# A change to a kernel

A Trainium2 kernel in raw Bass. Each change is traced through the code before it is run; then its result is given, and at the end why.

## The inputs

From the reference program:

~~~python
D_MODEL = 1024
BATCH = 1
SEQ = 1024
DEPTH = 1
DEC_BATCH = 8
DEC_SEQ = 16
PAST_LEN = 1024
CHUNK = 64
Q_BLOCK = 2 * CHUNK
N_HEADS = 16
HEAD_DIM = D_MODEL // N_HEADS
ATT_W = N_HEADS * HEAD_DIM
D_RNN = D_MODEL
RNN_BLOCKS = 16
RNN_BW = D_RNN // RNN_BLOCKS
CONV_W = 4
RG_C = 8.0
D_FF = ((8 * D_MODEL // 3 + 255) // 256) * 256
N_BRANCH = 2
N_MOD = 9
MACARON_W = 0.5
EPS = 1e-6
FGT_BIAS_INIT = 3.0
IN_COLS = 2 * D_RNN + 3 * ATT_W + N_HEADS + N_BRANCH * D_MODEL
IN_SPLITS = (D_RNN, 2 * D_RNN, 2 * D_RNN + ATT_W, 2 * D_RNN + 2 * ATT_W, 2 * D_RNN + 3 * ATT_W, 2 * D_RNN + 3 * ATT_W + N_HEADS, 2 * D_RNN + 3 * ATT_W + N_HEADS + D_MODEL)
kernel_name = 'hybrid_rglru_fox_macaron_stream_step'
~~~

The reference program's inputs, by name, type and shape:

~~~text
x_prompt: float32 [1, 1024, 1024]
x_sample: float32 [8, 16, 1024]
cache_k: float32 [1, 8, 1024, 16, 64]
cache_v: float32 [1, 8, 1024, 16, 64]
cache_logf: float32 [1, 8, 1024, 16]
state_conv: float32 [1, 8, 3, 1024]
state_rglru: float32 [1, 8, 1024]
c_prompt: float32 [1, 1024]
c_sample: float32 [8, 1024]
w_ada: float32 [1, 1024, 9216]
b_ada: float32 [1, 9216]
ffn1_norm: float32 [1, 1024]
ffn1_w1: float32 [1, 1024, 2816]
ffn1_w3: float32 [1, 1024, 2816]
ffn1_w2: float32 [1, 2816, 1024]
mix_norm: float32 [1, 1024]
w_in: float32 [1, 1024, 7184]
b_fgt: float32 [1, 16]
conv_w: float32 [1, 4, 1024]
conv_b: float32 [1, 1024]
rg_wa: float32 [1, 16, 64, 64]
rg_ba: float32 [1, 1024]
rg_wx: float32 [1, 16, 64, 64]
rg_bx: float32 [1, 1024]
rg_lam: float32 [1, 1024]
w_br_rnn: float32 [1, 1024, 1024]
w_br_att: float32 [1, 1024, 1024]
w_out: float32 [1, 1024, 1024]
ffn2_norm: float32 [1, 1024]
ffn2_w1: float32 [1, 1024, 2816]
ffn2_w3: float32 [1, 1024, 2816]
ffn2_w2: float32 [1, 2816, 1024]
final_norm: float32 [1024]
w_ada_f: float32 [1024, 2048]
b_ada_f: float32 [2048]
~~~

## The kernel

This version passes the check below. Parts that the changes do not touch are left out, as marked.

~~~python
import numpy as np
from contextlib import ExitStack
import concourse.bass as bass
from concourse import mybir
F32 = mybir.dt.float32
F32R = mybir.dt.float32r
ALU = mybir.AluOpType
ACT = mybir.ActivationFunctionType
D = 1024
TP, SB, ST = 1024, 8, 16
TS = SB * ST
T = TP + TS
PAST = 1024
H, HD = 16, 64
KT = D // 128
CH = 384
# ... lines 17 to 33 left out
def program(nc, ctx, a, o):
# ... lines 35 to 54 left out
    def sem(name):
        name, _ = LATER.get(name, (name, 0))
        if name not in S:
            S[name] = ctx.enter_context(nc.semaphore(name))
        return S[name]
    psum = ctx.enter_context(nc.psum_tensor("psum", [128, 8 * 512], F32))
    ps = [psum[:, 512 * n:512 * n + 512] for n in range(8)]
# ... lines 62 to 183 left out
    NEWK = PAST // 128
# ... lines 185 to 223 left out
    ou = [sb(patf, f"ou{n}", [128, TP]) for n in range(2)]
# ... lines 225 to 229 left out
    before = 16 * TP + 2 * 8 * HD + 3 * 16 + 128
# ... lines 231 to 282 left out
    def mm3(eng, out, whi, wlo, ahi, alo, first, last, opens=None):
# ... lines 284 to 286 left out
        eng.matmul(out, whi, alo, start=False, stop=False)
        return eng.matmul(out, wlo, ahi, start=False, stop=last)
# ... lines 289 to 376 left out
    def setup_scalar(eng):
        eng.sem_inc(sem("proj_free"), 6)
        eng.sem_inc(sem("tok_moved"), 2)
        eng.sem_inc(sem("ri_moved"), 2)
        for n in range(2):
            eng.sem_inc(sem(f"tok_stored{n}"), 16)
            eng.sem_inc(sem(f"st_stored{n}"), 16)
            eng.sem_inc(sem(f"a_stored{n}"), 16)
# ... lines 385 to 414 left out
    def setup_gpsimd(eng):
        eng.sem_inc(sem("w_lo_done"), CREDIT)
# ... lines 417 to 420 left out
        eng.affine_select(out=ident[:], in_=ident[:], compare_op=ALU.not_equal, fill=1.0, base=0,
                          pattern=[[-1, 128]], channel_multiplier=1).then_inc(sem("const"), 1)
# ... lines 423 to 425 left out
        eng.affine_select(out=mask_f[:], in_=mask_f[:], compare_op=ALU.is_ge, fill=MASKED, base=0,
                          pattern=[[-1, 128]], channel_multiplier=1).then_inc(sem("const"), 1)
# ... lines 428 to 433 left out
        eng.affine_select(out=mask_f[0:ST, :].rearrange("p (h q) -> p h q", q=ST),
                          in_=mask_f[0:ST, :].rearrange("p (h q) -> p h q", q=ST), compare_op=ALU.not_equal,
                          fill=1.0, base=0, pattern=[[0, 8], [-1, ST]], channel_multiplier=1).then_inc(sem("const"), 1)
# ... lines 437 to 449 left out
    def setup_tensor(eng):
        eng.sem_inc(sem("w_used"), CREDIT - 1)
        eng.sem_inc(sem("x_turned"), CREDIT)
        eng.sem_inc(sem("pa_s"), 16)
# ... lines 454 to 522 left out
    def setup_vector(eng):
        eng.sem_inc(sem("x_moved"), CREDIT)
        eng.sem_inc(sem("y_free"), CREDIT)
# ... lines 526 to 602 left out
        eng.activation(stats(n, c), stats(n, c), ACT.Sqrt, scale=1.0 / D, bias=eps_col[:]).then_inc(sem("rms_ready"), 1)
# ... lines 604 to 663 left out
        last = eng.reciprocal(bank, bank)
# ... lines 665 to 748 left out
    def wait_product(eng, f, p, w, j, s, first=False):
# ... lines 750 to 755 left out
    def wait_taken(eng, f, p, w, j, s, first=False):
# ... lines 757 to 767 left out
    def wait_step(eng, f, p, w, name, s, first=False):
# ... lines 769 to 790 left out
    def left_sum(eng, f, p, w, j, first=False):
# ... lines 792 to 800 left out
    def left_hi(eng, f, p, w, j, first=False):
# ... lines 802 to 849 left out
    def up_tensor(eng, f):
        def plain(n):
# ... lines 852 to 861 left out
            for which, bank in ((0, 2 * (n % 2)), (1, 2 * (n % 2) + 1)):
# ... lines 863 to 865 left out
                for k in range(KT):
                    opens = sem("w_used") if (n, which, k) == (0, 0, 0) else None
                    done = mm3(eng, ps[bank][:, 0:CH], whi[k], wlo[k], acts_hi[:, k, tokens_of(c)],
                               acts_lo[:, k, tokens_of(c)], k == 0, k == KT - 1, opens)
                if (n, which) == (5, 0):
                    done.then_inc(sem("w_used"), 1)
                if f == 1 and (n, which) == (0, 0):
                    norm_sum(eng, 2, 2)
            done.then_inc(sem("a_full"), 1)
        def product(p, w, j, s, first=False):
# ... lines 876 to 941 left out
        def keep(p, w, j, s, first=False):
# ... lines 943 to 946 left out
        def gate(p, j, s, first=False):
# ... lines 948 to 985 left out
        keep(0, 0, M1, 0, first=True)
        left_hi(eng, f, 0, 0, A22, first=True)
        keep(0, 0, M5, 0, first=True)
        gate(0, M2, 0, first=True)
        right_split_hi(eng, f, 1, T1)
        right_split_hi(eng, f, 1, T3)
        gate(0, M7, 0, first=True)
        right_split_hi(eng, f, 1, T2)
        right_split_hi(eng, f, 1, T4)
        gate(0, M3, 0, first=True)
        gate(0, M4, 0, first=True)
        keep(0, 0, M1, 1, first=True)
        left_hi(eng, f, 0, 1, A11)
        gate(0, M2, 1, first=True)
        left_hi(eng, f, 0, 1, A12)
        keep(0, 0, M5, 1, first=True)
        left_hi(eng, f, 0, 1, S1)
        left_hi(eng, f, 0, 1, S2)
        gate(0, M7, 1, first=True)
        left_hi(eng, f, 0, 1, S3)
        gate(0, M3, 1, first=True)
        left_hi(eng, f, 0, 1, S4)
        gate(0, M4, 1, first=True)
# ... lines 1009 to 1039 left out
        def out(p, w, j, s, other, first=False):
# ... lines 1041 to 1051 left out
        def c11(p, w, s, first=False):
# ... lines 1053 to 1055 left out
        def sum_u(p, w, s, first=False):
            wait_product(eng, f, p, w, M6, s, first)
            eng.tensor_tensor(m1[s][:], product_in(M6, s, first), m1[s][:], ALU.add).then_inc(sem("up_moved"), 1)
        def sum_v(p, w, s, first=False):
# ... lines 1060 to 1062 left out
        def sum_w(p, w, s, first=False):
            wait_product(eng, f, p, w, M7, s, first)
            eng.tensor_tensor(m1[s][:], product_in(M7, s, first), m1[s][:], ALU.add).then_inc(sem("up_step"), 1)
        def c22(p, w, s, first=False):
            wait_step(eng, f, p, w, "V", s, first)
            out(p, w, M7, s, m5[s][:], first)
        def c12(p, w, s, first=False):
            wait_product(eng, f, p, w, M3, s, first)
            out(p, w, M3, s, m5[s][:], first)
        def c21(p, w, s, first=False):
# ... lines 1073 to 1128 left out
        left_sum(eng, f, 0, 0, S1, first=True)
        left_sum(eng, f, 0, 0, S2, first=True)
# ... lines 1131 to 1138 left out
        left_sum(eng, f, 0, 0, S3, first=True)
        left_sum(eng, f, 0, 0, S4, first=True)
        right_split_lo(eng, f, 0, T4)
        c11(0, 0, 0, first=True)
        right_sum(eng, f, 1, T3)
        right_sum(eng, f, 1, T1)
        sum_u(0, 0, 0, first=True)
        right_sum(eng, f, 1, T2)
        sum_v(0, 0, 0, first=True)
        sum_w(0, 0, 0, first=True)
        c22(0, 0, 0, first=True)
        right_sum(eng, f, 1, T4)
        c12(0, 0, 0, first=True)
        right_split_lo(eng, f, 1, T1)
        c21(0, 0, 0, first=True)
        right_split_lo(eng, f, 1, T2)
        c11(0, 0, 1, first=True)
        left_sum(eng, f, 0, 1, S1)
        sum_u(0, 0, 1, first=True)
        sum_v(0, 0, 1, first=True)
        left_sum(eng, f, 0, 1, S2)
        sum_w(0, 0, 1, first=True)
        c22(0, 0, 1, first=True)
        left_sum(eng, f, 0, 1, S3)
        c12(0, 0, 1, first=True)
        left_sum(eng, f, 0, 1, S4)
        c21(0, 0, 1, first=True)
# ... lines 1166 to 1265 left out
    def load_down(eng, f, i, raw, p=None):
# ... lines 1267 to 1635 left out
    def add_gated(eng, bank, xt, d, c, gate, done, step):
# ... lines 1637 to 1642 left out
        last = eng.scalar_tensor_tensor(xt[:, d, t0:t0 + cp], bank[:, 0:cp], mods[:, gate, d, 0:1],
                                        xt[:, d, t0:t0 + cp], ALU.mult, ALU.add)
# ... lines 1645 to 1648 left out
        last.then_inc(sem(done), 1)
# ... lines 1650 to 1799 left out
        def body(i, first, last=False):
# ... lines 1801 to 1904 left out
    class Steps:
        def __init__(self, eng, name, base):
            self.eng, self.sem, self.base, self.n = eng, sem(name), base, 0
        def done(self, instruction):
# ... lines 1909 to 1913 left out
    def proj_vector(eng):
        eng.sem_inc(sem("rnn_done"), 2)
# ... lines 1916 to 1929 left out
        def body(i, first):
# ... lines 1931 to 1933 left out
            for t in range(2):
# ... lines 1935 to 1937 left out
                s.done(eng.memset(xpad[t][:, 0:PAD], 0.0))
# ... lines 1939 to 1941 left out
                s.done(eng.tensor_copy(xs_[:, :, 0:PAD], cs[:, :, :, ds(tile, 1)].rearrange("p s j n -> p s (j n)")))
                s.settle()
                for j in range(CONV_W):
                    w = channel(G_CONVW + KT * j, t)
                    for out, src in ((xc[t][:, 0:TP], xpad[t][:, j:j + TP]), (out_s, xs_[:, :, j:j + ST])):
                        if j == 0:
                            s.done(eng.tensor_scalar(out, src, w, channel(G_CONVB, t), ALU.mult, ALU.add))
                        else:
                            s.done(eng.scalar_tensor_tensor(out, src, w, out, ALU.mult, ALU.add))
# ... lines 1951 to 1956 left out
            for t in range(2):
# ... lines 1958 to 1960 left out
                s.done(eng.tensor_tensor(it[t][:], it[t][:], xc[t][:], ALU.mult))
                s.settle()
                s.done(eng.tensor_scalar(xc[t][:], rt[t][:], 1.0, None, ALU.add))
                s.settle()
                s.done(eng.reciprocal(xc[t][:], xc[t][:]))
                s.done(eng.tensor_scalar(rt[t][:], rt[t][:], -1.0, 1.0, ALU.mult, ALU.add))
                s.settle()
                s.done(eng.tensor_tensor(root, root, xc[t][:], ALU.mult))
                s.done(eng.tensor_tensor(rt[t][:], rt[t][:], xc[t][:], ALU.mult))
                s.settle()
                s.done(eng.tensor_tensor(it[t][:], it[t][:], root, ALU.mult))
                first_a, first_u = rt[t][:, TP:T:ST], it[t][:, TP:T:ST]
                s.done(eng.tensor_tensor(tmp8[t][:], first_a, h0[:].rearrange("p (s n) -> p s n", s=SB)[:, :, ds(tile, 1)].rearrange("p s n -> p (s n)"), ALU.mult))
                s.settle()
                s.done(eng.tensor_tensor(first_u, first_u, tmp8[t][:], ALU.add))
                s.done(eng.memset(first_a, 0.0))
                s.settle()
                s.done(eng.tensor_tensor_scan(xc[t][:], rt[t][:], it[t][:], 0.0, ALU.mult, ALU.add))
# ... lines 1979 to 1988 left out
    SLOTS = 12
# ... lines 1990 to 2070 left out
    def mix_tensor(eng):
# ... lines 2072 to 2106 left out
        def turn_probs(v, blocks):
            eng.wait_ge(sem("sa_exp"), v + 1)
            for kb in blocks:
                n = 128 if kb < NEWK else ST
                last = eng.transpose(psum[0:n, base + 128 * kb:base + 128 * kb + 128], sp[:, 128 * kb:128 * kb + n], ident[:])
            last.then_inc(sem("sa_pt"), 1)
        def weighted(v):
# ... lines 2114 to 2117 left out
            for kb in range(NEWK + 1):
                for p in range(4):
                    probs, val = ((spT[:, kb, 32 * p:32 * p + 32], vc[:, kb, 128 * p:128 * p + 128]) if kb < NEWK else
                                  (spT[0:ST, kb, 32 * p:32 * p + 32], vn[:, 128 * p:128 * p + 128]))
                    last = eng.matmul(psum[32 * p:32 * p + 32, base + 1280:base + 1408], probs, val,
                                      start=(kb == 0), stop=(kb == NEWK), skip_group_check=True)
# ... lines 2124 to 2127 left out
        def piece(i, s, first, last):
            u, b, g, at = unit_of(i, s)
            keys = s < WINDOWS * SLOTS
            done = not (first and s < SLOTS)
# ... lines 2132 to 2135 left out
            if done and at == 4:
                turn_probs(u - 1, (0, 1, 2, 3, 8))
            if done and at == 5:
# ... lines 2139 to 2143 left out
            if done and at == 7:
                weighted(u - 1)
            if done and at == 9:
# ... lines 2147 to 2152 left out
        def body(i, first=False, last=False):
# ... lines 2154 to 2175 left out
        body(0, first=True)
# ... lines 2177 to 2179 left out
    def mix_scalar(eng):
        def piece(i, s, first, last):
            u, b, g, at = unit_of(i, s)
            keys = s < WINDOWS * SLOTS
            done = not (first and s < SLOTS)
# ... lines 2185 to 2190 left out
            if done and at == 1:
# ... lines 2192 to 2194 left out
            if done and at == 4:
# ... lines 2196 to 2199 left out
            if done and at == 5:
# ... lines 2201 to 2203 left out
        def body(i, first=False, last=False):
# ... lines 2205 to 2226 left out
        body(0, first=True)
# ... lines 2228 to 2242 left out
        def body(i, first=False):
# ... lines 2244 to 2256 left out
        body(0, first=True)
        with eng.Fori(1, N_IT) as i:
            body(i)
    def mix_vector(eng):
# ... lines 2261 to 2264 left out
        def piece(i, s, first, last):
            u, b, g, at = unit_of(i, s)
            keys = s < WINDOWS * SLOTS
            done = not (first and s < SLOTS)
# ... lines 2269 to 2275 left out
            if done and at == 4:
# ... lines 2277 to 2281 left out
            if done and at == 8:
# ... lines 2283 to 2288 left out
            if done and at == 10:
                output(i, s // SLOTS - 1, u)
# ... lines 2291 to 2297 left out
        def output(i, w, u):
            b, g = i * 2 + w // 2, w % 2
            eng.wait_ge(sem("sa_o_turned"), u)
            out = psum[:, base + 1408:base + 1536].rearrange("p (k n) -> p k n", k=4)
            for half in range(2):
                rows = slice(64 * half, 64 * half + 64)
                last = eng.tensor_copy(att_s[rows, 4 * g:4 * g + 4, ds(b * ST, ST)], out[rows, :, ST * half:ST * half + ST])
            last.then_inc(sem("sa_out"), 1)
        def body(i, first=False, last=False):
# ... lines 2307 to 2310 left out
        body(0, first=True)
# ... lines 2312 to 2332 left out
            if j == 1:
                eng.wait_ge(sem("a_lo"), NC)
                head_loads(eng, 0, 0)
                head_bias(eng, 0, 0)
                head_values(eng, 0, 0)
            if j == 2:
                merge_loads_ahead(eng)
            for t in range(2):
                out(j, t)
                if j < 3:
                    gate_in(j + 1, t)
        eng.wait_ge(sem("state_out_ready"), 2)
        cp = o["conv_prompt"][0, 0]
        cs = o["conv_sample"][0].rearrange("s j d -> (s j) d")
        for dst, r0, r1 in ((cp, 0, 3), (cs, 3, 27), (o["rglru_prompt"][0], 27, 28), (o["rglru_sample"][0], 28, 36)):
            eng.dma_start(dst, state_out[r0:r1, :]).then_inc(sem("states_stored"), 16)
        eng.dma_start(shift_dram, state_out[64:64 + NSEQ, :]).then_inc(sem("states_stored"), 16)
    def brr_tensor(eng):
        for j in range(4):
            for n in range(6):
                t, c = n // 3, n % 3
                q = 6 * j + n
                if j == 0:
                    if n < 4:
                        eng.wait_ge(sem("proj_free"), G_BRR - 4 + n + 1 + 6)
                    if t == 0:
                        eng.wait_ge(sem("a_lo"), c + 1)
                else:
                    eng.wait_ge(sem("br_free"), q - 6 + 1)
                if n == 0:
                    wait_block(eng, B_BRR + j)
                whi, wlo = wcols(PAIR_SLOTS[j % 2][2], t)
                for k in range(KT):
                    last = mm3(eng, ps[n][:, 0:CH], whi[k], wlo[k], acts_hi[:, k, tokens_of(c)],
                               acts_lo[:, k, tokens_of(c)], k == 0, k == KT - 1,
                               sem("w_used") if (n, k) == (0, 0) else None)
                last.then_inc(sem("br_full"), 1)
            if j == 1:
                eng.wait_ge(sem("states_ready"), 2 * N_IT)
                eng.wait_ge(sem("sa_out"), UNITS)
                mods_ready(eng, 3)
                for half in range(2):
                    for k in range(4):
                        eng.transpose(ps[6 + half][0:36, 128 * k:128 * k + 128], states[:, 4 * half + k, :], ident[:])
                        last = eng.matmul(ps[6 + half][64:64 + NSEQ, 128 * k:128 * k + 128],
                                          mods[:, NORM_MODS[3][0], 4 * half + k, :], ident[:], start=True, stop=True)
                last.then_inc(sem("state_rows_turned"), 1)
    def brr_scalar(eng):
        for j in range(1, 4):
            split_hi(eng, B_BRR + j, PAIR_SLOTS[j % 2], BRR_RAWS[j % 2] + j // 2)
        eng.wait_ge(sem("state_rows_turned"), 1)
        for half in range(2):
            cols_ = slice(512 * half, 512 * half + 512)
            eng.activation(state_out[0:36, cols_], ps[6 + half][0:36, :], ACT.Copy)
            eng.activation(state_out[64:64 + NSEQ, cols_], ps[6 + half][64:64 + NSEQ, :],
                           ACT.Copy).then_inc(sem("state_out_ready"), 1)
    def brr_gpsimd(eng):
        for j in range(1, 4):
            split_lo(eng, B_BRR + j, PAIR_SLOTS[j % 2])
    def brr_vector(eng):
        for c in range(NC):
            eng.wait_ge(sem("a_hi"), c + 1)
            eng.tensor_tensor(acts_lo[:, :, tokens_of(c)], a_stage[c][:],
                              acts_hi[:, :, tokens_of(c)].bitcast(F32), ALU.subtract).then_inc(sem("a_lo"), 1)
        for j in range(4):
            for n in range(6):
                t, c = n // 3, n % 3
                eng.wait_ge(sem("br_full"), 6 * j + n + 1)
                if c == 0:
                    eng.wait_ge(sem(f"gate_loaded{t}"), 16 * (j + 1))
                eng.tensor_tensor(st[t][:, tokens_of(c)], ps[n][:, 0:CH], st[t][:, tokens_of(c)], ALU.mult).then_inc(sem("br_free"), 1)
    PAIRS = H // 2
    STEPS = 16
    QUARTERS = 8
    UNITS_BEFORE = (0, 1, 2, 3, 4, 6, 8, 10)
    HEAD_UNITS = 12
    vs_ = [v[:].rearrange("p (k n) -> p k n", n=128) for v in vs]
    pT_hi = [w[:].rearrange("p (k n) -> p k n", n=256) for w in w_hi[0:2]]
    pT_lo = [w[:].rearrange("p (k n) -> p k n", n=256) for w in w_lo[0:2]]
    def units_of(i, k):
# ... lines 2413 to 2419 stand in the diff
        v_rows = o["v_prompt"][0, 0].rearrange("(m p) h d -> p m (h d)", p=128)
        eng.dma_start(vh[hh][:], v_rows[:, :, ds(hd * 64, 64)]).then_inc(sem(f"vh_loaded{hh}"), 16)
    def head_loads(eng, i, ahead):
        for half in range(2):
            rows = slice(64 * half, 64 * half + 64)
            eng.dma_start(kf[rows, :], k_dram[ds(i * 128 + ahead * 64, 64), 0:TP]).then_inc(sem("kq_loaded"), 16)
            eng.dma_start(qf[rows, :], q_dram[ds(i * 128 + ahead * 64, 64), 0:TP]).then_inc(sem("kq_loaded"), 16)
    def att_sync(eng):
        for t in range(2):
            eng.wait_ge(sem(f"z1_stored{t}"), 64)
        eng.wait_ge(sem("states_stored"), 80)
        def keys_values(i, hh, ahead):
            hd = i * 2 + hh + ahead
            eng.wait_ge(sem("pa_split"), hd - 1 + 2)
            head_loads(eng, i, hh + ahead)
            if ahead == 2:
                eng.wait_ge(sem("v_split"), 2 * hd - 2)
            head_values(eng, hd, (hh + ahead) % 2)
        def store_inverse(i, hh):
            hd = i * 2 + hh
            eng.wait_ge(sem("rec_moved"), hd + 1)
            eng.dma_start(rec_dram[ds(hd, 1), :].rearrange("o (q p) -> q (o p)", p=128), rec_rows[:]).then_inc(sem("rec_stored"), 16)
        def load_inverse(i, hh):
            hd = i * 2 + hh
            rows = slice(64 * hh, 64 * hh + 64)
            eng.wait_ge(sem("a_lo"), NC + 1)
            eng.wait_ge(sem("pair_scaled"), i + 1)
            eng.wait_ge(sem("rec_stored"), hd * 16 + 16 + 32)
            eng.dma_start(rb[rows, :], rec_dram[ds(hd, 1), :].to_broadcast([64, TP])).then_inc(sem("rb_loaded"), 16)
        def move_low(i, hh):
            rows = slice(64 * hh, 64 * hh + 64)
            other = slice(64 - 64 * hh, 128 - 64 * hh)
            eng.wait_ge(sem("pair_split"), i + 1)
            eng.wait_ge(sem("pa_o"), i * 8 + 4 * hh + 4 + 2)
            eng.dma_start(lw[rows, :], ou[hh][other, :]).then_inc(sem(f"lw_loaded{hh}"), 16)
        def body(i, first=False, last=False):
            for hh in range(2):
                hd = i * 2 + hh
                if first and hh == 0:
                    keys_values(i, 0, 1)
                if not (last and hh == 1):
                    eng.wait_ge(sem("pa_max"), i * 16 + 8 * hh + 16)
                    head_bias(eng, hd + 1, 1 - hh)
                prev = (i if hh else i - 1, 1 - hh)
                if not (first and hh == 0):
                    store_inverse(*prev)
                    move_low(*prev)
                    load_inverse(*prev)
                if not last:
                    keys_values(i, hh, 2)
        body(0, first=True)
        with eng.Fori(1, PAIRS - 1) as i:
            body(i)
        body(PAIRS - 1, last=True)
        store_inverse(PAIRS - 1, 1)
        move_low(PAIRS - 1, 1)
        load_inverse(PAIRS - 1, 1)
    def att_tensor(eng):
        def scores(i, k):
            hh, qi = k // 8, k % 8
            keys = 128 * (qi + 1)
            if qi == 0:
                eng.wait_ge(sem("pa_split"), i * 2 + hh + 2)
            eng.wait_ge(sem("pa_max"), i * 16 + k - 2 + 1 + 16)
            lhs = q_hl[hh][:, 128 * qi:128 * qi + 128]
            for c0 in range(0, keys, 512):
                c1 = min(c0 + 512, keys)
                out = psum[:, 1024 * (k % 2) + c0:1024 * (k % 2) + c1]
                eng.matmul(out, lhs, k_hi[hh][:, c0:c1], start=True, stop=False)
                last = eng.matmul(out, lhs, k_lo[hh][:, c0:c1], start=False, stop=c1 < keys)
            last = eng.matmul(psum[:, 1024 * (k % 2) + keys - 128:1024 * (k % 2) + keys], ident_r[:], causal_r[:],
                              start=False, stop=True)
            last.then_inc(sem("pa_s"), 1)
# ... lines 2493 to 2499 stand in the diff
                for kb in range(k0, k1):
                    last = eng.transpose(ps[bank_of(k, n)][:, 128 * (kb - k0):128 * (kb - k0) + 128],
                                         pr[k % 4][:, 128 * kb:128 * kb + 128], ident[:])
                last.then_inc(sem("pa_t"), 1)
        def values(i, q, low):
            j, hh = q % 4, q // 4
            done = i * 2 * HEAD_UNITS + (HEAD_UNITS * hh + (UNITS_BEFORE + (HEAD_UNITS,))[2 * j + 2])
# ... lines 2507 to 2521 stand in the diff
            for k in range(STEPS):
                if k + 2 < STEPS:
                    scores(i, k + 2)
                elif not last:
                    scores(i + 1, k + 2 - STEPS)
                turn(i, k, first)
                if k >= 2:
                    values(i, (k - 2) // 2, k % 2 == 1)
                elif not first:
                    values(i - 1, QUARTERS - 1, k == 1)
        eng.wait_ge(sem("br_free"), 20)
        scores(0, 0)
        eng.wait_ge(sem("br_free"), 22)
        scores(0, 1)
        eng.wait_ge(sem("br_free"), 24)
        eng.wait_ge(sem("state_out_ready"), 2)
        body(0, first=True)
        with eng.Fori(1, PAIRS - 1) as i:
            body(i)
        body(PAIRS - 1, last=True)
# ... lines 2542 to 2548 stand in the diff
        eng.wait_ge(sem("pa_s"), hd * 8 + 8)
        eng.activation(k_hi[hh][:], kf[:], ACT.Copy)
        eng.activation(q_hl[hh][:], qf[:], ACT.Copy).then_inc(sem("pa_hi"), 1)
    def att_scalar(eng):
        eng.wait_ge(sem("br_full"), 24)
        eng.activation(acts_hi[:, :, TP:T], att_s[:], ACT.Copy).then_inc(sem("a_hi"), 1)
        def exp(i, k):
            hh, qi = k // 8, k % 8
            keys = 128 * (qi + 1)
            if qi == 0:
                eng.wait_ge(sem("pa_rec"), i * 2 + hh - 1 + 2)
            eng.wait_ge(sem("pa_max"), i * 16 + k + 1 + 16)
            eng.activation(pr[k % 4][:, 0:keys], pr[k % 4][:, 0:keys], ACT.Exp, bias=stat[:, k % 4, 0:1], scale=-1.0,
                           accum_out=ssum[:, hh, qi:qi + 1]).then_inc(sem("pa_exp"), 1)
        def body(i, first=False, last=False):
            if first:
                exp(i, 0)
            for k in range(STEPS):
                if k + 1 < STEPS:
                    exp(i, k + 1)
                elif not last:
                    exp(i + 1, 0)
                hh, qi = k // 8, k % 8
                q = k // 2
                for n, (e, k0, k1) in enumerate(units_of(i, k)):
                    eng.wait_ge(sem("pa_t"), e + 1)
                    if not (first and q < 2):
                        eng.wait_ge(sem("pa_vh"), i * 8 + q - 1)
                    eng.activation(pT_hi[q % 2][:, k0:k1, 128 * (qi % 2):128 * (qi % 2) + 128],
                                   ps[bank_of(k, n)][:, 0:128 * (k1 - k0)].rearrange("p (k n) -> p k n", n=128),
                                   ACT.Copy).then_inc(sem("pa_h"), 1)
                if k == 1:
                    split_head_hi(eng, i, i * 2 + 1, 1)
                if k == 9 and not last:
                    split_head_hi(eng, i, i * 2 + 2, 0)
                if k == 13 and last:
                    eng.wait_ge(sem("v_split"), 4 * PAIRS)
                    eng.wait_ge(sem("pa_s"), 16 * PAIRS + 16)
                    split_hi(eng, B_BRA, BRA_FIRST_SLOT, BRA_RAWS[0])
        body(0, first=True)
        with eng.Fori(1, PAIRS - 1) as i:
            body(i)
        body(PAIRS - 1, last=True)
        last = PAIRS - 1
        eng.wait_ge(sem("pair_scaled"), PAIRS + 1)
        eng.activation(acts_hi[:, last, 0:TP], lw[:], ACT.Copy).then_inc(sem("pair_hi"), 1)
    def split_head_lo(eng, hd, hh):
        eng.wait_ge(sem("pa_hi"), hd + 1)
        eng.tensor_tensor(k_lo[hh][:], kf[:], k_hi[hh][:].bitcast(F32), ALU.subtract).then_inc(sem("pa_k_lo"), 1)
        eng.wait_ge(sem("pa_k_lo"), hd + 1)
        low = slice(64, 128)
        eng.tensor_tensor(q_hl[hh][low, :], qf[low, :], q_hl[hh][low, :].bitcast(F32), ALU.subtract).then_inc(sem("pa_split"), 1)
        eng.wait_ge(sem("pa_split"), hd + 2)
    def split_values(eng, i, hd, hh, first=False):
        main, rest = slice(64 * hh, 64 * hh + 64), slice(64 - 64 * hh, 128 - 64 * hh)
        eng.wait_ge(sem(f"vh_loaded{hh}"), i * 16 + 16)
        if not first:
            eng.wait_ge(sem("pa_vl"), hd * 4 - 4)
        eng.tensor_tensor(vs_[hh][:, :, main], vh[hh][:], ones[:, 0:HD].unsqueeze(1).to_broadcast([128, TP // 128, HD]), ALU.mult).then_inc(sem("v_split"), 1)
        eng.wait_ge(sem("v_split"), 2 * hd + 1)
        eng.tensor_tensor(vs_[hh][:, :, rest], vh[hh][:], vs_[hh][:, :, main].bitcast(F32), ALU.subtract).then_inc(sem("v_split"), 1)
    def add_low(eng, i, hh):
        hd = i * 2 + hh
        rows = slice(64 * hh, 64 * hh + 64)
        eng.wait_ge(sem(f"lw_loaded{hh}"), i * 16 + 16)
        return eng.tensor_tensor(lw[rows, :], ou[hh][rows, :], lw[rows, :], ALU.add).then_inc(sem("pair_added"), 1)
    def scale_pair(eng, i):
        eng.wait_ge(sem("pair_added"), i * 2 + 2)
        eng.wait_ge(sem("rb_loaded"), i * 32 + 32)
        eng.tensor_tensor(lw[:], lw[:], rb[:], ALU.mult).then_inc(sem("pair_scaled"), 1)
        eng.wait_ge(sem("pair_scaled"), i + 2)
    def att_gpsimd(eng):
        eng.sem_inc(sem("pair_scaled"), 1)
        eng.sem_inc(sem("pair_split"), 1)
        eng.sem_inc(sem("pa_split"), 1)
        split_head_lo(eng, 0, 0)
        split_values(eng, 0, 0, 0, first=True)
        eng.wait_ge(sem("a_hi"), NC + 1)
        eng.wait_ge(sem("v_split"), 2)
        eng.tensor_tensor(acts_lo[:, :, TP:T], att_s[:], acts_hi[:, :, TP:T].bitcast(F32), ALU.subtract).then_inc(sem("a_lo"), 1)
        def pair(i):
            scale_pair(eng, i)
            hi = acts_hi[:, ds(i, 1), 0:TP].rearrange("p o t -> p (o t)")
            lo = acts_lo[:, ds(i, 1), 0:TP].rearrange("p o t -> p (o t)")
            eng.tensor_copy(hi, lw[:]).then_inc(sem("pair_hi"), 1)
            eng.wait_ge(sem("pair_hi"), i + 1)
            eng.tensor_tensor(lo, lw[:], hi.bitcast(F32), ALU.subtract).then_inc(sem("pair_split"), 1)
        def body(i, first=False, last=False):
            split_head_lo(eng, i * 2 + 1, 1)
            split_values(eng, i, i * 2 + 1, 1, first=first)
            if not first:
                eng.wait_ge(sem("v_split"), i * 4 + 4)
                add_low(eng, i - 1, 1)
                pair(i - 1)
                eng.wait_ge(sem("pair_split"), i + 1)
            if not last:
                split_head_lo(eng, i * 2 + 2, 0)
                split_values(eng, i + 1, i * 2 + 2, 0)
            if not last:
                eng.wait_ge(sem("v_split"), i * 4 + 6)
            add_low(eng, i, 0)
            if not last:
                eng.wait_ge(sem("pair_added"), i * 2 + 1)
        body(0, first=True)
        with eng.Fori(1, PAIRS - 1) as i:
            body(i)
        body(PAIRS - 1, last=True)
# ... lines 2656 to 2662 stand in the diff
        eng.wait_ge(sem("states_stored"), 80)
        def maxima(i, k):
            hh, qi = k // 8, k % 8
            keys = 128 * (qi + 1)
            eng.wait_ge(sem("pa_s"), i * 16 + k + 1 + 16)
            if qi == 0:
                eng.wait_ge(sem(f"kbias_loaded{hh}"), i * 16 + 16)
            eng.memset(wait_marks[:, k % 4:k % 4 + 1], 0.0)
            eng.tensor_tensor_reduce(pr[k % 4][:, 0:keys], psum[:, 1024 * (k % 2):1024 * (k % 2) + keys],
                                     kbias[hh][:, 0:keys], 1.0, 3e38, ALU.add, ALU.min, stat[:, k % 4, 0:1]).then_inc(sem("pa_max"), 1)
        def rec_out(hd, bank):
            eng.wait_ge(sem("rec_stored"), hd * 16 + 32)
            eng.tensor_copy(rec_rows[:], bank[0:8, 384:512]).then_inc(sem("rec_moved"), 1)
        def lows(i, k, first):
            qi, q = k % 8, k // 2
            for n, (e, k0, k1) in enumerate(units_of(i, k)):
                eng.wait_ge(sem("pa_h"), e + 1)
                if not (first and q < 2):
                    eng.wait_ge(sem("pa_vl"), i * 8 + q - 1)
                if k == 10 or (k == 2 and not first):
                    rec_out(i * 2 + k // 10 - 1, ps[bank_of(k, n)])
                cols_ = slice(128 * (qi % 2), 128 * (qi % 2) + 128)
                eng.tensor_tensor(pT_lo[q % 2][:, k0:k1, cols_],
                                  ps[bank_of(k, n)][:, 0:128 * (k1 - k0)].rearrange("p (k n) -> p k n", n=128),
                                  pT_hi[q % 2][:, k0:k1, cols_].bitcast(F32), ALU.subtract).then_inc(sem("pa_l"), 1)
        def output(i, q, first=False):
            hh, j = q // 4, q % 4
# ... lines 2690 to 2711 stand in the diff
                    inverse(i - 1, 1)
        maxima(0, 0)
        maxima(0, 1)
        body(0, first=True)
        with eng.Fori(1, PAIRS - 1) as i:
            body(i)
        body(PAIRS - 1, last=True)
        last = PAIRS - 1
        inverse(last, 1)
        eng.wait_ge(sem("state_rows_turned"), 2)
        rec_out(2 * PAIRS - 1, ps[4])
        output(last, 6)
        output(last, 7)
        add_low(eng, last, 1)
        scale_pair(eng, last)
        eng.wait_ge(sem("pair_hi"), PAIRS)
        eng.tensor_tensor(acts_lo[:, last, 0:TP], lw[:], acts_hi[:, last, 0:TP].bitcast(F32), ALU.subtract).then_inc(sem("pair_split"), 1)
    def pair_block(name):
        w = kview(a[name][0])
        return lambda j: w[:, :, 256 * j:256 * j + 256]
    def merge_loads_ahead(eng):
        load_block(eng, B_BRA, PAIR_SLOTS[0], pair_block("w_br_att")(0))
    def merge_sync(eng):
        eng.wait_ge(sem("pa_vl"), 8 * PAIRS)
        load_block(eng, B_BRA + 1, PAIR_SLOTS[1], pair_block("w_br_att")(1))
        def gate(q):
            n = merge_order(B_BRA, q // 6)[q % 6]
            tile, c = q // 6 * 2 + n // 3, n % 3
            if q >= 2:
                eng.wait_ge(sem("m_free"), q - 1)
            eng.dma_start(gb_t[q % 2][:], gb_dram[128 * tile:128 * tile + 128, tokens_of(c)]).then_inc(sem(f"gate_loaded{q % 2}"), 16)
        def z_in(d):
            eng.dma_start(zt[d][:], z1_dram[128 * d:128 * d + 128, :]).then_inc(sem("z1_loaded" if d < 3 else "z1_rest_loaded"), 16)
        gate(0)
        for d in range(3):
            z_in(d)
        eng.wait_ge(sem("pair_split"), PAIRS + 1)
        gate(1)
        z_in(3)
        load_block(eng, B_BRA + 2, PAIR_SLOTS[0], pair_block("w_br_att")(2))
        z_in(4)
        gate(2)
        gate(3)
        for d in range(5, KT):
            z_in(d)
        for q in range(4, 24):
            gate(q)
            if q == 6:
                load_block(eng, B_BRA + 3, PAIR_SLOTS[1], pair_block("w_br_att")(3))
            if q in (12, 18):
                j = q // 6 - 2
                load_block(eng, B_OUT + j, PAIR_SLOTS[j], pair_block("w_out")(j))
            if q == 13:
                eng.dma_start(x[:].rearrange("p k t -> p (k t)"), x_dram).then_inc(sem("x_again"), 16)
        for j in (2, 3):
            load_block(eng, B_OUT + j, PAIR_SLOTS[j % 2], pair_block("w_out")(j))
    def merge_order(block0, j):
        by_chunk = (block0, j) in ((B_BRA, 3), (B_OUT, 0), (B_OUT, 3))
        return (0, 3, 1, 4, 2, 5) if by_chunk else tuple(range(6))
    def merge_tensor(eng):
        for block0, done in ((B_BRA, "m_free"), (B_OUT, "o_free")):
            for j in range(4):
                for at, n in enumerate(merge_order(block0, j)):
                    t, c = n // 3, n % 3
                    if block0 == B_OUT and j == 0:
                        eng.wait_ge(sem("m_free"), 18 + at + 1)
                        if t == 0:
                            eng.wait_ge(sem("z_lo"), 8 * c + 8)
                    elif j == 0:
                        if at == 0:
                            eng.wait_ge(sem("pair_split"), PAIRS)
                            eng.wait_ge(sem("a_lo"), NC + 1)
                        if at == 4:
                            eng.wait_ge(sem("rec_moved"), 2 * PAIRS)
                    else:
                        eng.wait_ge(sem(done), 6 * (j - 1) + merge_order(block0, j - 1).index(n) + 1)
                    if at == 0:
                        wait_block(eng, block0 + j)
                    late = (block0, j) == (B_BRA, 0)
                    whi, wlo = wcols(BRA_FIRST_SLOT[2] if late else PAIR_SLOTS[j % 2][2], t)
                    for k in range(KT - late):
                        last = mm3(eng, ps[n][:, 0:CH], whi[k], wlo[k], acts_hi[:, k, tokens_of(c)],
                                   acts_lo[:, k, tokens_of(c)], k == 0, k == KT - 1,
                                   sem("w_used") if (at, k) == (0, 0) else None)
                    if late and at == 5:
                        eng.wait_ge(sem("pair_split"), PAIRS + 1)
                        for g in range(6):
                            whi, wlo = wcols(BRA_FIRST_SLOT[2], g // 3)
                            last = mm3(eng, ps[g][:, 0:CH], whi[KT - 1], wlo[KT - 1], acts_hi[:, KT - 1, tokens_of(g % 3)],
                                       acts_lo[:, KT - 1, tokens_of(g % 3)], False, True)
                            last.then_inc(sem("m_full"), 1)
                    if not late:
                        last.then_inc(sem("m_full"), 1)
                    if (block0, j) == (B_OUT, 3) and at in (2, 4):
                        norm_sum(eng, 2, at // 2 - 1)
# ... lines 2807 to 2987 left out
~~~

## The check

Each version is built for the chip and then run in the instruction-level simulator with its race detector on. The run must end, and the outputs must be finite and agree with the reference within bounds. A version can fail by a data race, a semaphore race, a deadlock, NaN or inf, wrong values, a read of memory that it has not written, or a refusal by the build. The simulator fills memory that was never written with NaN and refuses most reads of bytes that still belong to an earlier tile.

## Change 1, to the kernel above

~~~diff
--- before.py
+++ after.py
@@ -2413,7 +2413,9 @@
         first = i * 2 * HEAD_UNITS + (HEAD_UNITS * (k // 8) + UNITS_BEFORE[k % 8])
         return [(first + n, 4 * n, min(4 * n + 4, k % 8 + 1)) for n in range(k % 8 // 4 + 1)]
     def bank_of(k, n):
-        return 4 + (UNITS_BEFORE[k % 8] + n) % 2
+        return (4, 5, 7)[(UNITS_BEFORE[k % 8] + n) % 3]
+    def value_bank(q):
+        return ps[6][:, 256 * (q % 2):256 * (q % 2) + 256]
     def head_bias(eng, hd, hh):
         eng.dma_start(kbias[hh][:], bias_dram[ds(hd, 1), :].to_broadcast([128, TP])).then_inc(sem(f"kbias_loaded{hh}"), 16)
     def head_values(eng, hd, hh):
@@ -2493,7 +2495,7 @@
         def turn(i, k, first):
             eng.wait_ge(sem("pa_exp"), i * 16 + k + 1)
             for n, (e, k0, k1) in enumerate(units_of(i, k)):
-                eng.wait_ge(sem("pa_l"), e - 1 + 2)
+                eng.wait_ge(sem("pa_l"), e - 2 + 3)
                 if k == 10 or (k == 2 and not first):
                     eng.wait_ge(sem("pa_rec"), i * 2 + k // 10 + 2)
                     eng.transpose(ps[bank_of(k, n)][0:8, 384:512], srec[:, 1 - k // 10, :], ident[:])
@@ -2507,15 +2509,15 @@
             if not low:
                 if j == 0:
                     eng.wait_ge(sem("v_split"), i * 4 + 2 * hh + 2)
-                eng.wait_ge(sem("pa_o"), i * 8 + q - 2 + 1 + 2)
+                eng.wait_ge(sem("pa_o"), i * 8 + q - 1 + 1 + 2)
                 eng.wait_ge(sem("pa_h"), done)
             else:
-                eng.wait_ge(sem("pa_l"), done + 2)
+                eng.wait_ge(sem("pa_l"), done + 3)
             probs = (pT_lo if low else pT_hi)[q % 2]
             n = 2 * j + 2
             for kb in range(n):
                 q0 = 128 if kb == n - 1 else 0
-                last = eng.matmul(ps[6 + q % 2][:, q0:256], vs_[hh][:, kb, :], probs[:, kb, q0:256],
+                last = eng.matmul(value_bank(q)[:, q0:256], vs_[hh][:, kb, :], probs[:, kb, q0:256],
                                   start=(not low and kb == 0), stop=(low and kb == n - 1))
             last.then_inc(sem("pa_vl" if low else "pa_vh"), 1)
         def body(i, first=False, last=False):
@@ -2542,7 +2544,7 @@
         values(PAIRS - 1, QUARTERS - 1, False)
         values(PAIRS - 1, QUARTERS - 1, True)
         eng.wait_ge(sem("pa_rec"), 2 * PAIRS + 2)
-        eng.wait_ge(sem("pa_l"), PAIRS * 2 * HEAD_UNITS + 2)
+        eng.wait_ge(sem("pa_l"), PAIRS * 2 * HEAD_UNITS + 3)
         eng.transpose(ps[4][0:8, 384:512], srec[:, 1, :], ident[:]).then_inc(sem("state_rows_turned"), 1)
     def split_head_hi(eng, i, hd, hh):
         eng.wait_ge(sem("kq_loaded"), hd * 64 + 64)
@@ -2656,7 +2658,7 @@
         split_lo(eng, B_BRA, BRA_FIRST_SLOT)
     def att_vector(eng):
         eng.sem_inc(sem("pa_max"), 16)
-        eng.sem_inc(sem("pa_l"), 2)
+        eng.sem_inc(sem("pa_l"), 3)
         eng.sem_inc(sem("pa_o"), 2)
         eng.sem_inc(sem("pa_rec"), 2)
         eng.sem_inc(sem("rec_stored"), 32)
@@ -2690,22 +2692,22 @@
             eng.wait_ge(sem("pa_vl"), i * 8 + q + 1)
             if j == 0 and not first:
                 eng.wait_ge(sem("pair_added"), i * 2 + hh - 1)
-            eng.tensor_copy(ou[hh][:, 256 * j:256 * j + 256], ps[6 + q % 2][:, 0:256]).then_inc(sem("pa_o"), 1)
+            eng.tensor_copy(ou[hh][:, 256 * j:256 * j + 256], value_bank(q)).then_inc(sem("pa_o"), 1)
         def inverse(i, hh):
             hd = i * 2 + hh
             eng.wait_ge(sem("pa_exp"), i * 16 + 8 * hh + 8)
             eng.reciprocal(srec[:, hh, :], ssum[:, hh, :]).then_inc(sem("pa_rec"), 1)
         def body(i, first=False, last=False):
             for k in range(STEPS):
+                if k in (0, 2) and not first:
+                    output(i - 1, k // 2 + 6)
+                if k >= 4 and k % 2 == 0:
+                    output(i, (k - 4) // 2, first)
                 if k + 2 < STEPS:
                     maxima(i, k + 2)
                 elif not last:
                     maxima(i + 1, k + 2 - STEPS)
                 lows(i, k, first)
-                if k in (0, 2) and not first:
-                    output(i - 1, k // 2 + 6)
-                if k >= 4 and k % 2 == 0:
-                    output(i, (k - 4) // 2, first)
                 if k == 8:
                     inverse(i, 0)
                 if k == 0 and not first:
~~~

### Trace

1. The hunks, in order.
   - `bank_of` goes from banks 4 and 5 alternating to `(4, 5, 7)[... % 3]`. The new `value_bank(q)` gives half of bank 6, columns 256*(q%2) onward.
   - In `turn`, the `pa_l` wait becomes e-2+3.
   - In `values`, the high half's `pa_o` wait becomes i*8+q-1+1+2, the low half's `pa_l` wait becomes done+3, and the output moves to `value_bank(q)`.
   - In the tensor tail, the `pa_l` wait gains one.
   - In `att_vector`, the `pa_l` credit goes from 2 to 3.
   - In the vector code, `output` reads `value_bank(q)`, and the output calls in `body` move ahead of `maxima` and `lows`.

2. Does the unit-to-bank mapping stay cyclic across heads and pairs? A head has HEAD_UNITS = 12 units and a pair has 24, both multiples of 3. Bank = (4,5,7)[e%3] therefore holds for the global unit number e. Units 0 to 3 take banks 4, 5, 7, 4. Step 7 holds units 10 and 11, in banks 5 and 7, and the next head's unit 0 returns to bank 4.

3. Is a transpose bank free before it is rewritten? Unit e waits for `pa_l` >= e+1. With a credit of 3, that means e-2 real increments, so units 0 to e-3 are subtracted.
   - e=0 needs 1 and has 3. e=2 needs 3 and has 3. e=3 needs 4, which is the low of unit 0, the earlier user of bank 4.
   - The vector low waits for `pa_h`, so the scalar read of that bank has also ended.
   - For e=100 the wait is 101, i.e. 98 real lows, units 0 to 97. Unit 97 is the earlier user of the same bank.

4. Can the turn starve on lows? At k=4 the units are 4 and 5, and unit 5 needs unit 2, done in lows(2). At k=5 the units are 6 and 7, and unit 7 needs unit 4, from lows(4). Every need lies in an earlier step, so this wait closes no cycle.

5. The reciprocal rows use `ps[bank_of(k, n)][0:8, 384:512]` at k=2 and k=10. Both have UNITS_BEFORE = 2 and n = 0, so bank 7. The unit has three blocks, columns 0 to 383, so columns 384 to 511 are free. `rec_out` follows the `pa_h` wait for the same unit, and that unit's `pa_t` comes from a later transpose on the PE, whose matmuls complete in program order. The read is ordered.

6. Are banks 6 and 7 free at the start? brr leaves the state rows there. `eng.wait_ge(sem("state_out_ready"), 2)` stands before `body(0, first=True)`, and the scalar queue is strict FIFO, so both banks have been read. Bank 4 and bank 5 are covered by `br_free` 24.

7. Do the two halves of bank 6 collide or clear each other's bits? The Trainium skill's PSUM page says collisions go by bank and quadrant, and that a first matmul clears bits across the whole bank. Alternate halves thus give no concurrency, and the protection has to come from a full serialization. values(q, high) waits for `pa_o` >= 8i+q+2. With a credit of 2 this is 8i+q real outputs, so output(q-1) has ended. In its turn output(q) waits for `pa_vl` >= 8i+q+1. Matmul and copy never overlap in bank 6. The first matmul, kb=0, covers 0:256 since n >= 2, so all columns are opened. That side is race-free, at the price of a stricter wait.

8. Can that stricter wait be met in the steady body? Tensor does values(q, high) at k=2q+2. Vector does output(q-1) at k=2(q-1)+4 = 2q+2, now at the top of the step.
   - q=1: tensor step 4 needs `pa_o` 8i+3. Vector's output(0) sits at the top of its step 4, behind maxima(5) and lows(3). Those need scores(5) and turn(3), both from tensor step 3, and `pa_vl` from values(0, low), also step 3. Met.
   - q=0 and i>0: tensor step 4 is preceded by step 2, which needs 8i+2, i.e. output(i-1, 7). Vector issues it at the top of step 2, after values(7, low) at tensor step 1. Met.
   - q=7 and a following pair: values(i-1, 7, high) at tensor step 0 needs output(i-1, 6), at the top of vector step 0. Ahead of it are maxima(i, 1), fed by scores in tensor step 15, and lows(15), fed by turn(15). Met.

9. Do the moved outputs hang on `pair_added`? output(i,0) needs 2i-1, which is add_low(i-1, 0) at the end of GpSimd's body i-1. Its sync-side inputs include `rec_moved` from vector step 10 and `pa_o` for output 3, both of pair i-1. output(i,4) at step 12 needs 2i, which follows the store and move that start from vector step 2. The printed waits show no loop.

10. The last pair needs its own run, because no following body exists. With i=7, vector `body(last=True)` performs outputs for k=4 to 14, q=0 to 5. `pa_o` then stands at 2 + 56 + 6 = 64.

11. What does tensor want after its last body? The first tail call is `values(PAIRS - 1, QUARTERS - 1, False)`: q=7, and the wait is 56 + 7 - 1 + 1 + 2 = 65. So output(last, 6) must have run. Before the change it was 56+7-2+1+2 = 64, already met.

12. Where is output(last, 6)? The vector tail reads `inverse(last, 1)`, then `eng.wait_ge(sem("state_rows_turned"), 2)`, then `rec_out(2 * PAIRS - 1, ps[4])`, and only then `output(last, 6)`. The tail was not moved by the diff.

13. Who raises `state_rows_turned` to 2? The first increment comes from `brr_tensor` at j=1. An added credit would undermine `brr_scalar`'s wait for 1. The second is the tensor tail's transpose into `ps[4][0:8, 384:512]`, which stands after both `values(PAIRS - 1, QUARTERS - 1, ...)` calls. Tensor waits for `pa_o` 65, vector waits for `state_rows_turned` 2, and each increment is behind the other's wait. `pa_o` is otherwise raised only by the credit of 2 and by `output`, whose only call for q=6 of the last pair is the one blocked.

14. Remaining tail counts: `pa_l` 192+3 is right for 192 units, and bank 4 would be free for the last transpose. This is never reached.

15. Ranking: the bank rotation, the credits and bank 6's handoff hold in the printed code. The circular wait at the end of the last pair is independent of timing, so it occurs on every schedule. Forecast: attention runs through its last body, then tensor and vector stop for ever, and `merge_tensor` never starts.

Verdict before the run: it deadlocks (chance of passing: 2 in 100).

### Result

The version deadlocked.

~~~text
DeadlockException: Deadlock detected!
simulate(): machine quiescent with 16 timeline(s) still parked — deadlock:
  core 0 I-1194: parked on SemWait { wait: SyncWait { sync_type: semaphore, id: 171, ant_name: Some("rec_moved"), wait_mode: sem_ge_imm, wait_value: Some(16), wait_reg: None }, receive_overhead_ns: 0 }
  core 0 I-14514: parked on SemWait { wait: SyncWait { sync_type: semaphore, id: 174, ant_name: Some("pa_o"), wait_mode: sem_ge_imm, wait_value: Some(65), wait_reg: None }, receive_overhead_ns: 12 }
  core 0 I-21173: parked on SemWait { wait: SyncWait { sync_type: semaphore, id: 221, ant_name: Some("state_rows_turned"), wait_mode: sem_ge_imm, wait_value: Some(2), wait_reg: None }, receive_overhead_ns: 11 }
  core 0 I-3971: parked on SemWait { wait: SyncWait { sync_type: semaphore, id: 176, ant_name: Some("pair_scaled"), wait_mode: sem_ge_imm, wait_value: Some(9), wait_reg: None }, receive_overhead_ns: 8 }
  core 0 I-5317: parked on SemWait { wait: SyncWait { sync_type: semaphore, id: 198, ant_name: Some("w_hi_done"), wait_mode: sem_ge_imm, wait_value: Some(36), wait_reg: None }, receive_overhead_ns: 35 }
[cut]
~~~

## Trying a fix

Step 13 finds it: the message parks tensor on `pa_o` 65 and vector on `state_rows_turned` 2, each increment behind the other's wait. `rec_moved` 16 and `pair_scaled` 9 follow. The repair must run `output(last, 6)` before that vector wait; bank 6's handoff needs the 65.

~~~diff
--- before.py
+++ after.py
@@ -2721,7 +2721,7 @@
         last = PAIRS - 1
         inverse(last, 1)
+        output(last, 6)
         eng.wait_ge(sem("state_rows_turned"), 2)
         rec_out(2 * PAIRS - 1, ps[4])
-        output(last, 6)
         output(last, 7)
         add_low(eng, last, 1)
~~~

`output(last, 6)` needs `pa_vl` 63, which tensor raises in step 15 of the last body, so `pa_o` reaches 65. Tensor then finishes both values calls, finds `pa_rec` 18 and `pa_l` 195, and raises `state_rows_turned` to 2. Output 7 still reads bank 6 last and brings `pa_o` to 66. The remaining risk is a race or a wrong value from the shared bank that the stop hid; the printed waits show neither. Chance of passing: 91 in 100.

The patched version passed the check.

The run confirms that moving `output(last, 6)` ends the stop and that outputs agree; it was not run on a chip. The patch cures the cycle and gives up only that `rec_out` now follows one more output. "The repair must run `output(last, 6)` before that vector wait" is too strong: by the printed waits, the tail transpose with its two waits could instead stand ahead of both `values` calls. No other printed place needs mending.

## Why change 1 failed

The deciding rule comes from the code's own in-order waits: an engine stops at an unmet wait, so an increment written behind it cannot serve the engine that must feed it. Before the change the same tail order stood, but the old formula gave 64, already met by output 5. A chip would be harmed too: the Trainium skill's hang page lists unsatisfiable semaphore waits as a cause of hangs.

The trace in hindsight. Steps 11 to 13 decided it, with the count from step 10, and they hold. Recounted: 192 units, 98 real lows for e=100, `pa_o` 8i+1 real for q=1, `pair_added` 2i-1 after `add_low(i - 1, 0)`. The first result shows that the run got as far as the tail. The patched version keeps the bank rotation, the credit of 3 and the shared bank 6, and its pass bears out steps 2 to 9 for the checker. The trace named no second fault, and the pass showed none.

To carry over. When a ring of buffers loses one and the producer's wait for the consumer's release moves up by one, recount that wait in the code after the loop too. Check that the newly required release does not sit behind a wait that the waiting engine feeds later.
